# A change to a kernel

A Trainium2 kernel in raw Bass for eight cores. Each change is traced through the code before it is run; then its result is given, and at the end why.

## The inputs

From the reference program:

~~~python
D_MODEL = 2048
BATCH = 2
SEQ = 8192
DEPTH = 1
CHUNK = 128
A_HEADS = 8
A_WIDTH = D_MODEL
A_HEAD_DIM = A_WIDTH // A_HEADS
B_WIDTH = D_MODEL
CONV_WIDTH = 3
N_BRANCH = 2
DN_ALPHA = (2.0 * DEPTH) ** 0.25
DN_BETA = (8.0 * DEPTH) ** -0.25
LN_EPS = 1e-5
IN_WIDTHS = (A_WIDTH, A_WIDTH, A_WIDTH, B_WIDTH, B_WIDTH, B_WIDTH, B_WIDTH, D_MODEL, D_MODEL)
IN_COLS = 3 * A_WIDTH + 4 * B_WIDTH + N_BRANCH * D_MODEL
def setup_inputs(seed: int = 0) -> dict:
    key = jax.random.key(seed)
    ks = jax.random.split(key, 16)
    nrm = jax.random.normal
    x = nrm(ks[0], (BATCH, SEQ, D_MODEL), jnp.float32)
    w_in = nrm(ks[1], (DEPTH, D_MODEL, IN_COLS), jnp.float32) * D_MODEL ** -0.5
    b_gate = 0.02 * nrm(ks[2], (DEPTH, N_BRANCH * D_MODEL), jnp.float32)
    ln_v_g = 1.0 + 0.02 * nrm(ks[3], (DEPTH, A_WIDTH), jnp.float32)
    ln_v_b = 0.02 * nrm(ks[4], (DEPTH, A_WIDTH), jnp.float32)
    w_s = nrm(ks[5], (DEPTH, A_HEADS, CHUNK, CHUNK), jnp.float32) * (0.5 * CHUNK ** -0.5)
    b_s = 1.0 + 0.02 * nrm(ks[6], (DEPTH, A_HEADS, CHUNK), jnp.float32)
    conv_w = nrm(ks[7], (DEPTH, CONV_WIDTH, B_WIDTH), jnp.float32) * CONV_WIDTH ** -0.5
    conv_b = 0.02 * nrm(ks[8], (DEPTH, B_WIDTH), jnp.float32)
    w_oa = nrm(ks[9], (DEPTH, A_WIDTH, D_MODEL), jnp.float32) * (A_WIDTH ** -0.5 * DN_BETA)
    w_ob = nrm(ks[10], (DEPTH, B_WIDTH, D_MODEL), jnp.float32) * (B_WIDTH ** -0.5 * DN_BETA)
    w_out = nrm(ks[11], (DEPTH, D_MODEL, D_MODEL), jnp.float32) * (D_MODEL ** -0.5 * DN_BETA)
    ln_g = 1.0 + 0.02 * nrm(ks[12], (DEPTH, D_MODEL), jnp.float32)
    ln_b = 0.02 * nrm(ks[13], (DEPTH, D_MODEL), jnp.float32)
    return {"x": x, "w_in": w_in, "b_gate": b_gate, "ln_v_g": ln_v_g, "ln_v_b": ln_v_b,
            "w_s": w_s, "b_s": b_s, "conv_w": conv_w, "conv_b": conv_b,
            "w_oa": w_oa, "w_ob": w_ob, "w_out": w_out, "ln_g": ln_g, "ln_b": ln_b}
~~~

## The kernel

This version passes the check below. Parts that the changes do not touch are left out, as marked.

~~~python
import numpy as np
import concourse.bass as bass
import concourse.mybir as mybir
from concourse.bass_utils import run_bass_kernel_spmd
F32 = mybir.dt.float32
BF16 = mybir.dt.bfloat16
U8 = mybir.dt.uint8
ALU = mybir.AluOpType
AF = mybir.ActivationFunctionType
N_CORES = 8
D = 2048
KC = D // 128
SEQ = 8192
TOK = 2048
HALO = 2
LN_EPS = 1e-5
DN_ALPHA = 2.0 ** 0.25
NV = 8
NSLAB = 8 + 64 + 32
NQ = 160
NCH = TOK // 128
TILES = ((1, 1), (1, 0), (0, 1), (0, 0))
def q_u(h, tp): return 4 * h + 2 * tp
def q_z(h, tp): return 4 * h + 2 * tp + 1
def q_b(j, m, tp): return 32 + 8 * j + 2 * m + tp
def q_g(s, tp): return 96 + 2 * s + tp if s < 13 else 122 + 3 * tp + s - 13
def q_o(tp, pr, b, r): return 128 + 16 * tp + 4 * pr + 2 * b + r
def w_uz(h, m): return NV + 2 * h + m
def w_b(j, m): return NV + 16 + 4 * j + m
def w_g(s): return NV + 48 + s
def w_o(q): return NV + 64 + q - 128
SLAB_OF = [0] * NQ
SIDE_OF = [0] * NQ
# ... lines 34 to 48 left out
FIRST_Q = {w: SLAB_OF.index(w) for w in range(NV, NSLAB)}
LAST_Q = {w: NQ - 1 - SLAB_OF[::-1].index(w) for w in range(NV, NSLAB)}
V_ITEMS = [[(0, 0), (0, 1), (1, 0), (1, 1), (0, 2), (0, 3), (1, 2), (1, 3)]] + [[divmod(i, 4) for i in range(8)]] * 15
def v_head(g, hh): return 2 * (g // 4) + hh
def v_done(h): return 8 * (4 * (h // 2) + 3) + (8 if h % 2 else 4)
def mx_tiles(h, tp): return [4 * (4 * (h // 2) + 2 * tp + t) + 2 * (h % 2) + dh for t in range(2) for dh in range(2)]
LOAD_AT = {w: LAST_Q[w - 3] + 1 if w - 3 >= NV else 0 for w in range(NV + 2, NSLAB)}
SUMS_AT = {w: LAST_Q[w - 2] + 1 if w - 2 >= NV else 0 for w in range(NV + 1, NSLAB)}
W_OWN = w_g(15)
SUMS_AT[W_OWN] = FIRST_Q[W_OWN] - 1
def sums_of(w): return 2 if w == W_OWN else w % 2
DG = [(c, n) for p in range(2) for c in range(4) for n in (2 * p, 2 * p + 1)]
DG += [(c, n) for c in range(4, NCH) for n in range(4)]
NXY = 6
def build_program():
    nc = bass.Bass("TRN2", target_bir_lowering=False)
    xT_d = nc.dram_tensor("xT", [16, 128, 2048], F32, kind="ExternalInput").ap()
    xh_d = nc.dram_tensor("xh", [128, 32], F32, kind="ExternalInput").ap()
    xtok_d = nc.dram_tensor("xtok", [TOK, D], F32, kind="ExternalInput").ap()
    w_v_d = nc.dram_tensor("w_v", [8, 128, 4096], F32, kind="ExternalInput").ap()
    w_q_d = nc.dram_tensor("w_q", [64, 128, 4096], F32, kind="ExternalInput").ap()
    w_o_d = nc.dram_tensor("w_o", [16, 128, 4096], F32, kind="ExternalInput").ap()
    w_out_d = nc.dram_tensor("w_out", [4, 128, 8192], F32, kind="ExternalInput").ap()
    wsT_d = nc.dram_tensor("wsT", [128, 8 * 128], F32, kind="ExternalInput").ap()
    bs_t = nc.dram_tensor("bs", [8, 128], F32, kind="ExternalInput")
    pp_d = nc.dram_tensor("pp", [128, 128], F32, kind="ExternalInput").ap()
    lng_t = nc.dram_tensor("lng", [1, D], F32, kind="ExternalInput")
    lnb_t = nc.dram_tensor("lnb", [1, D], F32, kind="ExternalInput")
    out_d = nc.dram_tensor("out", [TOK, D], F32, kind="ExternalOutput").ap()
    mx_d = nc.dram_tensor("mx_s", [16, 128, 4, 512], F32).ap()
    y_d = nc.dram_tensor("y_s", [4, 128, 6, 8, 512], BF16).ap()
    g_d = nc.dram_tensor("g_s", [32, 128, 4, 512], F32).ap()
    wo_s = nc.dram_tensor("wo_s", [16, 128, 4096], BF16).ap()
    wf_s = nc.dram_tensor("wf_s", [4, 128, 8192], BF16).ap()
    mg_d = nc.dram_tensor("mg_s", [4, 128, 16, 512], BF16).ap()
    XB = 57344
    RAW_O = 2 * XB
    R2_O = RAW_O + 3 * 8192
    T_O = R2_O + 32768
    PP_O = T_O + 36864
    ST_O = PP_O + 576
    XH_O = ST_O + 2048
    ARENA = XH_O + 64
    assert ARENA <= 212000, ARENA
    arena = nc.alloc_sbuf_tensor("arena", [128, ARENA], U8)
    ps = nc.alloc_psum_tensor("ps", [128, 8, 512], F32)
    def view(off, nbytes, dt, pattern=None, **kw):
        v = arena[:, off:off + nbytes].bitcast(dt)
        if pattern is not None:
            v = v.rearrange(pattern, **kw)
        return v
    XR = [[view(s * XB + b * 8192, 8192, BF16, "p (k t) -> p k t", k=8) for b in range(7)] for s in range(2)]
    XRX = [[view(s * XB + b * 8192, 8192, BF16, "p (h k t) -> p k h t", h=2, k=8) for b in range(7)] for s in range(2)]
    XRF = [[view(s * XB + b * 8192, 8192, BF16) for b in range(7)] for s in range(2)]
    XTRA = [[view(R2_O + s * 16384 + b * 8192, 8192, BF16) for b in range(2)] for s in range(2)]
    def xplain(tp, par, j):
        if par == j:
            return XRF[tp][par]
        return XTRA[tp][0] if par == 0 else XTRA[tp][1]
    RAW = [view(RAW_O + i * 8192, 8192, BF16) for i in range(3)]
    SUMS_O = (R2_O, R2_O + 10240, T_O + 26624)
    SUMS = [view(o, 10240, BF16, "p (s k c) -> p s k c", s=5, k=8) for o in SUMS_O]
    SUMF = [view(o, 10240, BF16, "p (s f) -> p s f", s=5) for o in SUMS_O]
    S2 = [view(R2_O + 20480 + i * 2048, 2048, F32) for i in range(2)]
    TE = view(R2_O + 24576, 2048, F32)
    GB = view(R2_O + 26624, 2048, F32)
    GV = [view(T_O + i * 1024, 1024, F32) for i in range(12)]
    VH = [view(T_O + 12288 + i * 512, 512, BF16) for i in range(16)]
    CC = view(T_O + 20480, 8192, F32, "p (k t) -> p k t", k=16)
    WSB = view(T_O + 28672, 2048, BF16, "p (h t) -> p h t", h=8)
    MX = [view(T_O + 30720 + i * 2048, 2048, F32) for i in range(3)]
    MXB = view(T_O, 8192, F32, "p (s t) -> p s t", s=4)
    UB = view(T_O + 12288, 8192, F32, "p (s t) -> p s t", s=4)
    YS = view(T_O + 20512, 8192, BF16, "p (s t) -> p s t", s=8)
    SZ = [view(T_O + 30720 + i * 2048, 2048, F32) for i in range(2)]
    HB = [view(T_O + i * 8200, 8200, F32) for i in range(2)]
    TMP = view(T_O + 16400, 4096, F32)
    HBH = view(T_O, 16400, F32, "p (c t) -> p c t", c=2)[:, :, 0:2]
    GT = [view(T_O + i * 8192, 8192, F32, "p (s t) -> p s t", s=4) for i in range(2)]
    OG = [[view(T_O + (1 - b) * 16384 + r * 8192, 8192, F32, "p (s t) -> p s t", s=4) for r in range(2)] for b in range(2)]
    MGT = [view(o, 4096, BF16, "p (c t f) -> p c t f", c=2, t=2) for o in (T_O + 32768, R2_O + 28672)]
    WO = [view((n // 2) * XB + (n % 2) * 16384, 16384, BF16, "p (k n) -> p k n", k=KC) for n in range(4)]
    WOF = [view((n // 2) * XB + (n % 2) * 16384, 16384, BF16) for n in range(4)]
    MGS = [view(s * XB + 32768, 16384, BF16, "p (k t) -> p k t", k=KC) for s in range(2)]
    XY = [view(RAW_O + i * 8192, 8192, F32) for i in (2, 0, 3, 1, 4, 5)]
    LNG = view(T_O, 8192, F32)
    LNB = view(T_O + 8192, 8192, F32)
    PP = view(PP_O, 512, F32)
    STAT = view(ST_O, 2048, F32)
    XHS = STAT[:, 160:164]
    XHALO = view(XH_O, 64, BF16, "p (k t) -> p k t", k=KC)
    S_WSF = view(16384, 4096, F32, "p (h t) -> p h t", h=8)
    S_WSF2 = view(16384, 4096, F32)
    S_BS = view(20480, 4096, F32, "p (h t) -> p h t", h=8)
    S_ONE = view(24576, 512, F32)
    NHALF = STAT[:, 128:136]
    EPS_AP = STAT[:, 144:145]
    def pp_lnvg(dc): return PP[:, dc:dc + 1]
    def pp_lnvb(dc): return PP[:, 16 + dc:16 + dc + 1]
    def pp_convw(k, g): return PP[:, 32 + k * 16 + g:32 + k * 16 + g + 1]
    def pp_convb(g): return PP[:, 80 + g:80 + g + 1]
    def pp_bgate(i): return PP[:, 96 + i:96 + i + 1]
    def mv_of(g): return STAT[:, 32 + (g % 2) * 16:48 + (g % 2) * 16].rearrange("p (c t) -> p c t", c=8)
    def rs_of(g): return STAT[:, 64 + (g % 2) * 16:72 + (g % 2) * 16]
    def ve_of(g): return STAT[:, 96 + (g % 2) * 16:104 + (g % 2) * 16]
    def last_blocks(): return [XY[(NCH - 1) % NXY][:, n * 512:(n + 1) * 512] for n in range(4)]
    def d_base(c): return 192 + (c % 6) * 48
    def b21(q): return ps[:, 4 * (q % 2), :]
    def b12(q): return ps[:, 4 * (q % 2) + 1, :]
    def b11(q): return ps[:, 4 * (q % 2) + 2, :]
    def b22(q): return ps[:, 4 * (q % 2) + 3, :]
    def bank(q, k): return (b22, b21, b12, b11)[k](q)
    def plain(w, i, j): return RAW[w % 3].rearrange("p (j i k c) -> p j i k c", j=2, i=2, k=8)[:, j, i]
    def plainf(w, i, j): return RAW[w % 3].rearrange("p (j i f) -> p j i f", j=2, i=2)[:, j, i]
    s_wc = nc.alloc_semaphore("s_wc")
    s_set = nc.alloc_semaphore("s_set")
    s_setp = nc.alloc_semaphore("s_setp")
    s_ones = nc.alloc_semaphore("s_ones")
    s_tri = nc.alloc_semaphore("s_tri")
    s_pp = nc.alloc_semaphore("s_pp")
    s_wsd = nc.alloc_semaphore("s_wsd")
    s_bsd = nc.alloc_semaphore("s_bsd")
    s_xh = nc.alloc_semaphore("s_xh")
    s_x = [nc.alloc_semaphore("s_x%d" % i) for i in range(8)]
    s_raw = [nc.alloc_semaphore("s_raw%d" % i) for i in range(3)]
    s_v = nc.alloc_semaphore("s_v")
    s_gv = nc.alloc_semaphore("s_gv")
    s_dv = nc.alloc_semaphore("s_dv")
    s_rs = nc.alloc_semaphore("s_rs")
    s_mp = nc.alloc_semaphore("s_mp")
    s_mx = nc.alloc_semaphore("s_mx")
    s_mxs = [nc.alloc_semaphore("s_mxs%d" % i) for i in range(3)]
    s_xs = nc.alloc_semaphore("s_xs")
    s_ws = nc.alloc_semaphore("s_ws")
    s_q = nc.alloc_semaphore("s_q")
    s_st = nc.alloc_semaphore("s_st")
    s_s2 = nc.alloc_semaphore("s_s2")
    s_con = nc.alloc_semaphore("s_con")
    s_mxl = nc.alloc_semaphore("s_mxl")
    s_um = nc.alloc_semaphore("s_um")
    s_y = nc.alloc_semaphore("s_y")
    s_yn = nc.alloc_semaphore("s_yn")
    s_y2 = nc.alloc_semaphore("s_y2")
    s_ys = nc.alloc_semaphore("s_ys")
    s_hp = nc.alloc_semaphore("s_hp")
    s_ha = nc.alloc_semaphore("s_ha")
    s_hd = nc.alloc_semaphore("s_hd")
    s_tm = nc.alloc_semaphore("s_tm")
    s_cv = nc.alloc_semaphore("s_cv")
    s_gs = [nc.alloc_semaphore("s_gs%d" % i) for i in range(2)]
    s_yb = [[nc.alloc_semaphore("s_yb%d_%d" % (s, b)) for b in range(7)] for s in range(2)]
    s_og = [[[nc.alloc_semaphore("s_og%d_%d_%d" % (b, r, k)) for k in range(4)] for r in range(2)] for b in range(2)]
    s_mg = nc.alloc_semaphore("s_mg")
    s_ms = [[nc.alloc_semaphore("s_ms%d_%d" % (r, t)) for t in range(2)] for r in range(2)]
    s_wo = [nc.alloc_semaphore("s_wo%d" % i) for i in range(4)]
    s_ml = [nc.alloc_semaphore("s_ml%d" % i) for i in range(2)]
    s_ln = nc.alloc_semaphore("s_ln")
    s_xy = [nc.alloc_semaphore("s_xy%d" % i) for i in range(NXY)]
    s_d = nc.alloc_semaphore("s_d")
    s_res = nc.alloc_semaphore("s_res")
    s_bn = nc.alloc_semaphore("s_bn")
    s_ag = nc.alloc_semaphore("s_ag")
    s_sd = nc.alloc_semaphore("s_sd")
    s_rc = nc.alloc_semaphore("s_rc")
    s_nm = nc.alloc_semaphore("s_nm")
    s_lg = nc.alloc_semaphore("s_lg")
    s_lz = nc.alloc_semaphore("s_lz")
    s_lb = nc.alloc_semaphore("s_lb")
    s_out = [nc.alloc_semaphore("s_out%d" % i) for i in range(NXY)]
    def dv_st(g, c): return 25 * g + 2 * c + 1
    def dv_mv(g, c): return 25 * g + 2 * c + 2
    def dv_ve(g): return 25 * g + 17
    def dv_vh(g, c): return 25 * g + 18 + c
    def y_uz(h, tp): return 2 * h + tp
    def y_b(j, tp): return 16 + 2 * j + tp
    def run_pe(e):
        def raw(w):
            e.wait_ge(s_raw[w % 3], 16 * (w // 3 + 1))
        def product(out, lhs, rhs, more=False):
            for k in range(8):
                m = e.matmul(out, lhs[:, k], rhs[:, k], start=(k == 0 and not more), stop=(k == 7), skip_group_check=more)
            m.then_inc(s_q, 1)
        def v_group(g):
            tp, t = divmod(g % 4, 2)
            for i, (hh, c) in enumerate(V_ITEMS[g]):
                n = 8 * g + i
                h = v_head(g, hh)
                wv = RAW[h % 3].rearrange("p (k c) -> p k c", k=KC)
                if c == 0:
                    raw(h)
                if g < 4 and hh == 0 and c % 2 == 0:
                    e.wait_ge(s_x[2 * g + c // 2], 32)
                if n >= 4:
                    e.wait_ge(s_gv, n - 3)
                for k in range(KC):
                    xk = xplain(tp, k % 2, t).rearrange("p (h k t) -> p h k t", h=2, k=8)
                    m = e.matmul(ps[:, n % 4, 0:256], xk[:, c // 2, k // 2, (c % 2) * 128:(c % 2 + 1) * 128], wv[:, k, :],
                                 start=(k == 0), stop=(k == KC - 1))
                m.then_inc(s_v, 1)
        def mix(g):
            for i in range(4):
                hh, dh = divmod(i, 2)
                h = v_head(g, hh)
                e.wait_ge(s_dv, dv_vh(g, V_ITEMS[g].index((hh, 3))))
                if g > 0:
                    e.wait_ge(s_mx, 4 * (g - 1) + i + 1)
                else:
                    e.wait_ge(s_set, 18)
                for c4 in range(4):
                    m = e.matmul(ps[:, 4 + i, c4 * 128:(c4 + 1) * 128], VH[(g % 2) * 8 + hh * 4 + c4][:, dh * 128:(dh + 1) * 128],
                                 WSB[:, h, :], start=True, stop=True)
                m.then_inc(s_mp, 1)
        def halo_rows(q, w):
            for i in range(2):
                for k in range(KC):
                    m = e.matmul(b22(q)[:, 2 * i:2 * i + 2], plain(w, i, k % 2)[:, k // 2, :], XHALO[:, k, :], start=(k == 0), stop=(k == KC - 1))
            m.then_inc(s_hp, 1)
        def quad(q):
            w, s = SLAB_OF[q], SIDE_OF[q]
            j, ph = divmod(q - 32, 8)
            first_halo = 32 <= q < 96 and ph == 0
            second_halo = 32 <= q < 96 and ph == 2
            ysrc = 16 * ((q - 128) // 16 + 1) if q >= 128 else 0
            mov = XR[s] if q >= 128 else XRX[s]
            raw(w)
            e.wait_ge(s_ws, 5 * (w - NV) + 1)
            if q == 0:
                e.wait_ge(s_xs, 10)
            if first_halo or second_halo:
                if j == 0 and first_halo:
                    e.wait_ge(s_xh, 16)
                e.wait_ge(s_con, 4 * (q - 2) + 1)
                halo_rows(q, w)
            if q >= 2:
                e.wait_ge(s_con, 4 * (q - 2) + 2)
            else:
                e.wait_ge(s_gv, 125) if q == 0 else e.wait_ge(s_mx, 61)
            if ysrc:
                e.wait_ge(s_yb[s][0], ysrc)
            product(b21(q), SUMS[sums_of(w)][:, 1], mov[0])
            if q >= 2:
                e.wait_ge(s_con, 4 * (q - 2) + 3)
            else:
                e.wait_ge(s_gv, 126) if q == 0 else e.wait_ge(s_mx, 62)
            if ysrc:
                e.wait_ge(s_yb[s][3], ysrc)
            product(b12(q), plain(w, 0, 0), mov[3])
# ... lines 296 to 330 left out
        for half in range(2):
            e.matmul(ps[:, 4 + half, :], S_ONE, S_WSF2[:, half * 512:(half + 1) * 512], start=True, stop=True).then_inc(s_setp, 1)
        for g in range(1, 16):
            v_group(g)
# ... lines 335 to 339 left out
        for dg, (c, n) in enumerate(DG):
            tb = c // 4
            if c == 0 or (c % 4 == 0 and n == 0):
                e.wait_ge(s_ml[tb % 2], 16 * (tb // 2 + 1))
                if c == 0:
# ... lines 345 to 349 left out
            for k in range(KC):
                m = e.matmul(ps[:, dg % 8, :], MGS[tb % 2][:, k, (c % 4) * 128:(c % 4 + 1) * 128], WO[n][:, k, :],
                             start=(k == 0), stop=(k == KC - 1))
            m.then_inc(s_d, 1)
    def run_act(e):
        def second(q):
            e.wait_ge(s_q, 7 * q + 1)
            if q >= 2:
                e.wait_ge(s_st, 6 * (q - 2) + 1)
            e.activation(out=S2[q % 2], in_=b21(q), func=AF.Copy).then_inc(s_s2, 1)
        def tile_done(q, k):
            e.wait_ge(s_st, 6 * q + (3, 4, 5, 6)[k])
        def store_mg(u, r, t):
            tp, pr = divmod(u, 4)
            ee = 2 * pr + r
            e.wait_ge(s_mg, 4 * (2 * u + r) + (3 if t else 4))
            e.dma_start(out=mg_d[tp * 2 + t][:, 2 * ee:2 * ee + 2, :], in_=MGT[r][:, :, t, :]).then_inc(s_ms[r][t], 16)
        def last_tap(j, tp, c):
            cv = 2 * (2 * j + tp) + 1 - c
            e.wait_ge(s_con, 4 * q_b(j, 1, tp) + (2 if c else 4))
            e.wait_ge(s_cv, 2 * cv)
            e.activation(out=TMP, in_=HB[c][:, 2 + tp * 1024:1026 + tp * 1024], func=AF.Identity,
                         bias=pp_convb(2 * j + c), scale=pp_convw(2, 2 * j + c)).then_inc(s_tm, 1)
        for n in range(128):
            e.wait_ge(s_v, n + 1)
            if n >= 12:
                e.wait_ge(s_dv, dv_vh((n - 12) // 8, (n - 12) % 8))
            e.activation(out=GV[n % 12], in_=ps[:, n % 4, 0:256], func=AF.Gelu_apprx_tanh).then_inc(s_gv, 1)
        for h in range(8):
            for tp in range(2):
# ... lines 380 to 416 left out
                    last_tap(j, 0, 0)
                last_tap(j, tp, 1)
            second(q_b(j, 2, 0))
            last_tap(j, 1, 0)
            second(q_b(j, 2, 1))
            for tp in range(2):
                n = y_b(j, tp)
                q = q_b(j, 3, tp)
                second(q)
                for k in range(4):
                    tile_done(q, k)
                    e.wait_ge(s_y, 4 * n + k - 1)
                    e.activation(out=SZ[k % 2], in_=bank(q, k), func=AF.Silu).then_inc(s_con, 1)
        for q in range(96, 128):
            s = SLAB_OF[q] - w_g(0)
            i = q - 96
            second(q)
            for k, (c, t) in enumerate(TILES):
                tile_done(q, k)
                if k == 0:
                    e.wait_ge(s_y, 128)
                    e.wait_ge(s_gs[i % 2], 16 * (i // 2))
                e.activation(out=GT[i % 2][:, 2 * c + t, :], in_=bank(q, k), func=AF.Sigmoid,
                             bias=pp_bgate((s % 2) * 16 + (s // 2) * 2 + c)).then_inc(s_con, 1)
        for q in range(128, NQ):
            second(q)
            if q > 130 and (q - 1) // 2 % 2:
                u, r = (q - 129) // 4, (q - 1) % 2
                for t in (1, 0):
                    store_mg(u, r, t)
        for t in (1, 0):
            store_mg(7, 1, t)
        for c in range(NCH):
            so = d_base(c)
            e.wait_ge(s_ag, c + 1)
            if c >= 6:
                e.wait_ge(s_rc, 2 * (c - 6) + 1)
            e.activation(out=STAT[:, so + 28:so + 29], in_=STAT[:, so + 25:so + 26], func=AF.Sqrt, bias=EPS_AP).then_inc(s_sd, 1)
            e.wait_ge(s_rc, 2 * c + 2)
            for blk in [XY[c % NXY]] if c < NCH - 1 else last_blocks():
                e.activation(out=blk, in_=blk, func=AF.Identity, bias=STAT[:, so + 31:so + 32],
                             scale=STAT[:, so + 30:so + 31]).then_inc(s_nm, 1)
        for n in (1, 3):
            e.wait_ge(s_lz, n + 1)
            e.dma_start(out=out_d[(NCH - 1) * 128:, n * 512:(n + 1) * 512], in_=last_blocks()[n]).then_inc(s_out[(NCH - 1) % NXY], 16)
    def run_dve(e):
        def xsum(tp, b):
            i, j, op = {2: ((0, 0), (1, 1), ALU.add), 3: ((0, 1), (1, 1), ALU.subtract), 4: ((1, 0), (0, 0), ALU.subtract),
                        5: ((0, 0), (0, 1), ALU.add), 6: ((1, 0), (1, 1), ALU.add)}[b]
            for t in range(4):
                e.wait_ge(s_x[tp * 4 + t], 32)
            e.tensor_tensor(out=XRF[tp][b], in0=xplain(tp, *i), in1=xplain(tp, *j), op=op).then_inc(s_xs, 1)
        def wsum(w, i):
            k, (ai, aj), (bi, bj), op, used = ((1, (1, 0), (1, 1), ALU.add, 1), (0, (0, 0), (1, 1), ALU.add, 3),
                                               (3, (1, 0), (0, 0), ALU.subtract, 4), (2, (0, 0), (0, 1), ALU.add, 6),
                                               (4, (0, 1), (1, 1), ALU.subtract, 7))[i]
            if i == 0:
                e.wait_ge(s_raw[w % 3], 16 * (w // 3 + 1))
            if w == NV:
                e.wait_ge(s_v, 8 * 14)
            elif w == NV + 1:
                e.wait_ge(s_v, 128)
            elif w == W_OWN:
                e.wait_ge(s_ys, 16 * 32)
            else:
                e.wait_ge(s_q, 7 * LAST_Q[w - 2] + used)
            e.tensor_tensor(out=SUMF[sums_of(w)][:, k], in0=plainf(w, ai, aj), in1=plainf(w, bi, bj), op=op).then_inc(s_ws, 1)
        def begin(q):
            for w in range(NV + 1, NSLAB):
                if SUMS_AT[w] == q:
                    for i in range(5):
                        wsum(w, i)
        def t32(q):
            e.wait_ge(s_s2, q + 1)
            e.wait_ge(s_q, 7 * q + 2)
            e.tensor_tensor(out=TE, in0=b12(q), in1=S2[q % 2], op=ALU.subtract).then_inc(s_st, 1)
        def t321(q):
            e.wait_ge(s_st, 6 * q + 1)
            e.wait_ge(s_q, 7 * q + 3)
            e.tensor_tensor(out=TE, in0=TE, in1=b11(q), op=ALU.add).then_inc(s_st, 1)
        def d22(q):
            e.wait_ge(s_st, 6 * q + 2)
            e.wait_ge(s_q, 7 * q + 4)
            e.tensor_tensor(out=b22(q), in0=TE, in1=b22(q), op=ALU.add).then_inc(s_st, 1)
        def c22(q):
            t32(q)
            t321(q)
            d22(q)
        def g21(q):
            e.wait_ge(s_q, 7 * q + 5)
            e.tensor_tensor(out=GB, in0=TE, in1=b21(q), op=ALU.add).then_inc(s_st, 1)
        def g12(q):
            e.wait_ge(s_st, 6 * q + 4)
            e.wait_ge(s_q, 7 * q + 6)
            e.tensor_tensor(out=GB, in0=GB, in1=b12(q), op=ALU.subtract).then_inc(s_st, 1)
        def c11(q):
            e.wait_ge(s_st, 6 * q + 5)
            e.wait_ge(s_q, 7 * q + 7)
            e.tensor_tensor(out=b11(q), in0=GB, in1=b11(q), op=ALU.add).then_inc(s_st, 1)
        def mix_out(g, tiles):
            for i in tiles:
                n = 4 * g + i
                dc = 2 * v_head(g, i // 2) + i % 2
                e.wait_ge(s_mp, n + 1)
                if n >= 3:
                    e.wait_ge(s_mxs[n % 3], 16 * (n // 3))
                e.scalar_tensor_tensor(out=MX[n % 3].rearrange("p (c t) -> p c t", c=4),
                                       in0=ps[:, 4 + i, :].rearrange("p (c t) -> p c t", c=4), scalar=pp_lnvg(dc),
                                       in1=CC[:, dc, :].unsqueeze(1).broadcast_to([128, 4, 128]),
                                       op0=ALU.mult, op1=ALU.add).then_inc(s_mx, 1)
        def y_slot(k): return (1, 7, 6, 0)[k]
        def y_tile(n, k, qz, a):
            e.wait_ge(s_con, 4 * qz + k + 1)
            if k == 0 and n > 0:
                e.wait_ge(s_ys, 16 * n)
            e.tensor_tensor(out=YS[:, y_slot(k), :], in0=a, in1=SZ[k % 2], op=ALU.mult).then_inc(s_y, 1)
        def y_sums(n):
            e.wait_ge(s_y, 4 * n + 4)
            e.tensor_tensor(out=YS[:, 2, :], in0=YS[:, 6, :], in1=YS[:, 1, :], op=ALU.subtract).then_inc(s_yn, 1)
            e.tensor_tensor(out=YS[:, 3, :], in0=YS[:, 7, :], in1=YS[:, 0, :], op=ALU.subtract).then_inc(s_yn, 1)
            e.tensor_tensor(out=YS[:, 4, :], in0=YS[:, 0, :], in1=YS[:, 6, :], op=ALU.add).then_inc(s_yn, 1)
            e.tensor_tensor(out=YS[:, 5, :], in0=YS[:, 7, :], in1=YS[:, 1, :], op=ALU.add).then_inc(s_yn, 1)
        def y_sum11(br, tp, q):
            for b in range(2):
                e.wait_ge(s_yb[br][b], 16 * (tp + 1))
            e.wait_ge(s_q, 7 * q + 3)
            e.tensor_tensor(out=XRF[br][2], in0=XRF[br][0], in1=XRF[br][1], op=ALU.add).then_inc(s_y2, 1)
        def conv_of(j, tp, c): return 2 * (2 * j + tp) + 1 - c
        def conv1(j, tp, c):
            cv, o = conv_of(j, tp, c), tp * 1024
            e.wait_ge(s_tm, cv + 1)
            if tp == 0:
                e.wait_ge(s_hd, j + 1)
            e.scalar_tensor_tensor(out=TMP, in0=HB[c][:, o + 1:o + 1025], scalar=pp_convw(1, 2 * j + c), in1=TMP,
                                   op0=ALU.mult, op1=ALU.add).then_inc(s_cv, 1)
        def conv0(j, tp, c):
            cv, o = conv_of(j, tp, c), tp * 1024
            e.wait_ge(s_cv, 2 * cv + 1)
            e.scalar_tensor_tensor(out=HB[c][:, o:o + 1024], in0=HB[c][:, o:o + 1024], scalar=pp_convw(0, 2 * j + c), in1=TMP,
                                   op0=ALU.mult, op1=ALU.add).then_inc(s_cv, 1)
# ... lines 557 to 559 left out
        for g in range(16):
            MV, RS, VE = mv_of(g), rs_of(g), ve_of(g)
# ... lines 562 to 573 left out
            if g >= 2:
                e.wait_ge(s_mp, 4 * (g - 1))
            for c, (hh, c4) in enumerate(V_ITEMS[g]):
                e.tensor_scalar(out=VH[(g % 2) * 8 + hh * 4 + c4], in0=GV[(8 * g + c) % 12], scalar1=MV[:, c, 0:1], scalar2=RS[:, c:c + 1],
                                op0=ALU.subtract, op1=ALU.mult).then_inc(s_dv, 1)
            if g > 0:
                mix_out(g - 1, (3,))
            if g == 0:
# ... lines 582 to 586 left out
                for dc in range(16):
                    h = dc // 2
                    e.scalar_tensor_tensor(out=CC[:, dc, :], in0=ps[:, 4 + h // 4, (h % 4) * 128:(h % 4 + 1) * 128], scalar=pp_lnvb(dc),
                                           in1=S_BS[:, h, :], op0=ALU.mult, op1=ALU.add).then_inc(s_set, 1)
                e.wait_ge(s_set, 18)
# ... lines 592 to 596 left out
        for h in range(8):
            for tp in range(2):
# ... lines 599 to 616 left out
                for k, (c, t) in enumerate(TILES):
                    e.wait_ge(s_um, 4 * n + k + 1)
                    y_tile(n, k, q, UB[:, 2 * c + t, :])
                    if k == 0:
                        g12(q)
                    elif k == 1:
                        c11(q)
                y_sums(n)
        def h_tile(j, tp, k):
            c, t = TILES[k]
            q = q_b(j, 1, tp)
            hb = HB[c][:, 2 + tp * 1024 + t * 512:514 + tp * 1024 + t * 512]
            if k == 0:
                e.wait_ge(s_con, 4 * q_b(j, 0, tp) + 4)
            e.wait_ge(s_st, 6 * q + 3 + k)
            e.tensor_tensor(out=hb, in0=hb, in1=bank(q, k), op=ALU.mult).then_inc(s_con, 1)
        def bb_tile(j, tp, k):
            c, t = TILES[k]
            q = q_b(j, 2, tp)
            cvt = HB[c][:, tp * 1024 + t * 512:512 + tp * 1024 + t * 512]
            e.wait_ge(s_st, 6 * q + 3 + k)
            e.wait_ge(s_cv, 4 * (2 * j + tp) + (2 if c else 4))
            e.tensor_tensor(out=cvt, in0=cvt, in1=bank(q, k), op=ALU.mult).then_inc(s_con, 1)
        def yb_tile(j, tp, k):
            c, t = TILES[k]
            e.wait_ge(s_con, 4 * q_b(j, 2, tp) + k + 1)
            y_tile(y_b(j, tp), k, q_b(j, 3, tp), HB[c][:, tp * 1024 + t * 512:512 + tp * 1024 + t * 512])
# ... lines 644 to 753 left out
        for q in range(128, NQ):
# ... lines 755 to 760 left out
            for k, (c, t) in enumerate(TILES):
                if k == 1:
                    g21(q)
                elif k == 2:
                    g12(q)
                elif k == 3:
                    c11(q)
                e.wait_ge(s_st, 6 * q + 3 + k)
                e.wait_ge(s_og[b][r][k], 16 * (u + 1))
                og = OG[b][r][:, 2 * c + t, :]
                e.tensor_tensor(out=og, in0=og, in1=bank(q, k), op=ALU.mult).then_inc(s_con, 1)
        def scale_shift(c):
            so = d_base(c)
            e.wait_ge(s_sd, c + 1)
            e.reciprocal(out=STAT[:, so + 30:so + 31], in_=STAT[:, so + 28:so + 29]).then_inc(s_rc, 1)
            e.wait_ge(s_rc, 2 * c + 1)
            e.scalar_tensor_tensor(out=STAT[:, so + 31:so + 32], in0=STAT[:, so + 24:so + 25], scalar=-1.0,
                                   in1=STAT[:, so + 30:so + 31], op0=ALU.mult, op1=ALU.mult).then_inc(s_rc, 1)
        def gain(c):
            if c == 0:
                e.wait_ge(s_ln, 32)
            e.wait_ge(s_nm, c + 1)
            e.tensor_tensor(out=XY[c % NXY], in0=XY[c % NXY], in1=LNG, op=ALU.mult).then_inc(s_lg, 1)
        closed = []
        for dg, (c, n) in enumerate(DG):
            so = d_base(c)
            blk = XY[c % NXY][:, n * 512:(n + 1) * 512]
            e.wait_ge(s_xy[c % NXY], 16 * (c // NXY + 1))
            e.wait_ge(s_d, dg + 1)
            e.scalar_tensor_tensor(out=blk, in0=blk, scalar=float(DN_ALPHA), in1=ps[:, dg % 8, :], op0=ALU.mult,
                                   op1=ALU.add).then_inc(s_res, 1)
            e.wait_ge(s_res, dg + 1)
            if c >= 6 and n == 0:
                e.wait_ge(s_nm, c - 5)
            e.bn_stats(out=STAT[:, so + n * 6:so + (n + 1) * 6], in_=blk).then_inc(s_bn, 1)
            if closed and n in (0, 2) and closed[-1][1] == 0:
                scale_shift(closed[-1][0])
                closed[-1][1] = 1
            elif closed and n in (1, 3) and closed[-1][1] == 1:
                gain(closed[-1][0])
                closed[-1][1] = 2
            if n == 3:
                e.wait_ge(s_bn, dg + 1)
                e.bn_aggr(out=STAT[:, so + 24:so + 26], in_=STAT[:, so:so + 24]).then_inc(s_ag, 1)
                closed.append([c, 0])
        scale_shift(NCH - 1)
        for n, blk in enumerate(last_blocks()):
            e.wait_ge(s_nm, NCH + n)
            e.tensor_tensor(out=blk, in0=blk, in1=LNG[:, n * 512:(n + 1) * 512], op=ALU.mult).then_inc(s_lg, 1)
            e.wait_ge(s_lg, NCH + n)
            e.tensor_tensor(out=blk, in0=blk, in1=LNB[:, n * 512:(n + 1) * 512], op=ALU.add).then_inc(s_lz, 1)
    def run_pool(e):
        def load_slab(w):
            if w == NV + 64:
                e.wait_ge(s_wc, 16 * 24)
            src = w_v_d[w] if w < NV else w_q_d[w - NV] if w < NV + 64 else wo_s[(w - NV - 64) % 16]
            e.dma_start(out=RAW[w % 3], in_=src).then_inc(s_raw[w % 3], 16)
        def load_x(tp, j, half):
            for par in range(2):
                dst = xplain(tp, par, j)[:, half * 2048:(half + 1) * 2048]
                src = xT_d[((tp * 2 + j) * 2 + half) * 2 + par]
                e.dma_start(out=dst, in_=src).then_inc(s_x[tp * 4 + j * 2 + half], 16)
        def begin(q):
            for w in range(NV + 2, NSLAB):
                if LOAD_AT[w] == q:
                    if w == NV + 2:
                        e.wait_ge(s_v, 128)
                    else:
                        e.wait_ge(s_q, 7 * (LAST_Q[w - 3] + 1))
                    load_slab(w)
        load_slab(0)
        load_x(0, 0, 0)
        load_slab(1)
        load_x(0, 0, 1)
        load_x(0, 1, 0)
        load_x(0, 1, 1)
        load_x(1, 0, 0)
        load_x(1, 0, 1)
        load_x(1, 1, 0)
        load_x(1, 1, 1)
        load_slab(2)
        e.dma_start(out=XHALO, in_=xh_d.rearrange("p (k t) -> p k t", k=KC)).then_inc(s_xh, 16)
        e.wait_ge(s_wsd, 16)
        e.affine_select(out=S_WSF, in_=S_WSF, pattern=[[0, 8], [1, 128]], compare_op=ALU.is_ge, fill=0.0, base=0,
                        channel_multiplier=-1).then_inc(s_tri, 1)
        for g in range(16):
            for w in range(3, NV + 2):
                if (v_done(w - 3) - 1) // 8 == g:
                    e.wait_ge(s_v, v_done(w - 3))
                    load_slab(w)
            e.wait_ge(s_dv, dv_ve(g))
            e.tensor_tensor(out=rs_of(g), in0=ve_of(g), in1=NHALF[:, 0:8], op=ALU.pow).then_inc(s_rs, 1)
        for h in range(8):
            for tp in range(2):
                n = y_uz(h, tp)
                q = q_u(h, tp)
                begin(q)
                e.wait_ge(s_mxl, 16 * (n + 1))
                for k, (c, t) in enumerate(TILES):
                    u = UB[:, 2 * c + t, :]
                    e.wait_ge(s_con, 4 * q + k + 1)
                    e.tensor_tensor(out=u, in0=u, in1=MXB[:, 2 * c + t, :], op=ALU.mult).then_inc(s_um, 1)
                begin(q + 1)
        for q in range(32, 128):
            begin(q)
            if 34 <= q < 82 and q % 2 == 0:
                i = (q - 34) // 2
                e.wait_ge(s_q, 7 * q)
                if i < 16:
                    e.dma_start(out=wo_s[i], in_=w_o_d[i]).then_inc(s_wc, 16)
                else:
                    n, half = divmod(i - 16, 2)
                    e.dma_start(out=wf_s[n][:, half * 4096:(half + 1) * 4096],
                                in_=w_out_d[n][:, half * 4096:(half + 1) * 4096]).then_inc(s_wc, 16)
        for q in range(128, NQ):
            u, b, r = (q - 128) // 4, (q // 2) % 2, q % 2
            begin(q)
            if q == 158:
                e.wait_ge(s_q, 7 * 158)
                for n in range(2):
                    e.dma_start(out=WOF[n], in_=wf_s[n]).then_inc(s_wo[n], 16)
            if b == 1:
                for k, (c, t) in enumerate(TILES):
                    e.wait_ge(s_con, 4 * q + k + 1)
                    if k < 2 and u > 0:
                        e.wait_ge(s_ms[r][t], 16 * u)
                    e.tensor_tensor(out=MGT[r][:, c, t, :], in0=OG[0][r][:, 2 * c + t, :], in1=OG[1][r][:, 2 * c + t, :],
                                    op=ALU.add).then_inc(s_mg, 1)
        e.wait_ge(s_q, 7 * NQ)
        for n in range(2, 4):
            e.dma_start(out=WOF[n], in_=wf_s[n]).then_inc(s_wo[n], 16)
        e.wait_ge(s_ln, 32)
        for c in range(NCH - 1):
            e.wait_ge(s_lg, c + 1)
            e.tensor_tensor(out=XY[c % NXY], in0=XY[c % NXY], in1=LNB, op=ALU.add).then_inc(s_lb, 1)
    def run_sp(e):
        e.dma_start(out=PP, in_=pp_d).then_inc(s_pp, 16)
        e.wait_ge(s_x[0], 32)
        e.dma_start(out=S_WSF, in_=wsT_d.rearrange("p (h t) -> p h t", h=8)).then_inc(s_wsd, 16)
        e.dma_start(out=S_BS, in_=bass.AP(bs_t, 0, [[0, 128], [128, 8], [1, 128]])).then_inc(s_bsd, 16)
        def store_mx(g):
            tp, t = divmod(g % 4, 2)
            for i in range(4):
                n = 4 * g + i
                e.wait_ge(s_mx, n + 1)
                e.dma_start(out=mx_d[y_uz(v_head(g, i // 2), tp)][:, 2 * (i % 2) + t, :], in_=MX[n % 3]).then_inc(s_mxs[n % 3], 16)
        def load_mx(n):
            h, tp = divmod(n, 2)
            for i in mx_tiles(h, tp):
                e.wait_ge(s_mxs[i % 3], 16 * (i // 3 + 1))
            if n > 0:
                e.wait_ge(s_um, 4 * n)
            else:
                e.wait_ge(s_dv, dv_vh(15, 7))
            e.dma_start(out=MXB, in_=mx_d[n]).then_inc(s_mxl, 16)
        def store_y(n):
            e.wait_ge(s_yn, 4 * (n + 1))
            br, m = divmod(n, 16)
            i, tp = divmod(m, 2)
            e.dma_start(out=y_d[br * 2 + tp][:, :, i, :], in_=YS[:, 0:6, :]).then_inc(s_ys, 16)
        def gate_at(w, ee, tp): return q_g(2 * ee + w, tp) - 96
        Y_ORDER = ((0, 1), (3, 2), (5, 4), (1, 6), (4, 5), (6, 7))
        def load_y(br, tp, q, at):
            b, used = Y_ORDER[at]
            e.wait_ge(s_ys, 16 * (16 * br + 14 + tp + 1))
            e.wait_ge(s_q, 7 * q + used)
            e.dma_start(out=XR[br][b], in_=y_d[br * 2 + tp][:, b if b < 2 else b - 1]).then_inc(s_yb[br][b], 16)
        def load_og(b, r, k, u):
            tp, pr = divmod(u, 4)
            c, t = TILES[k]
            i = gate_at(b, 2 * pr + r, tp)
            e.wait_ge(s_gs[i % 2], 16 * (i // 2 + 1))
            e.dma_start(out=OG[b][r][:, 2 * c + t], in_=g_d[i][:, 2 * c + t]).then_inc(s_og[b][r][k], 16)
        def load_xy(c):
            e.dma_start(out=XY[c % NXY], in_=xtok_d[c * 128:(c + 1) * 128, :]).then_inc(s_xy[c % NXY], 16)
        for g in range(15):
            store_mx(g)
        load_mx(0)
        store_mx(15)
        for n in range(16):
            if n < 15:
                load_mx(n + 1)
            store_y(n)
        for n in range(16, 32):
            store_y(n)
        for q in range(96, 128):
            i = q - 96
            e.wait_ge(s_con, 4 * q + 4)
# ... lines 949 to 971 left out
        for u in range(8):
# ... lines 973 to 985 left out
            for r in range(2):
                for k in range(4):
                    e.wait_ge(s_mg, 4 * (2 * u + r) + k + 1)
                    load_og(0, r, k, u + 1)
                if u == 3 and r == 0:
                    load_y(1, 1, 143, 0)
                    load_y(1, 1, 143, 1)
                elif u == 3:
                    for at in range(2, 6):
                        load_y(1, 1, 143, at)
# ... lines 996 to 1030 left out
        def _(e):
            run_pe(e)
        @block.scalar
        def _(e):
            run_act(e)
        @block.vector
        def _(e):
            run_dve(e)
        @block.gpsimd
        def _(e):
            run_pool(e)
        @block.sync
        def _(e):
            run_sp(e)
    return nc
_NC_CACHE = {}
def _get_program():
    if "nc" not in _NC_CACHE:
        _NC_CACHE["nc"] = build_program()
    return _NC_CACHE["nc"]
def _prepare(x, w_in, b_gate, ln_v_g, ln_v_b, w_s, b_s, conv_w, conv_b, w_oa, w_ob, w_out, ln_g, ln_b,
             cores=range(N_CORES)):
    x = np.asarray(x, dtype=np.float32)
    f = lambda a: np.ascontiguousarray(np.asarray(a, dtype=np.float32))
    w_in0 = f(w_in[0])
    w_v = f(w_in0[:, D:2 * D].reshape(16, 128, 8, 256).transpose(2, 1, 0, 3)).reshape(8, 128, 4096)
    def quad_slabs(w):
        return w.reshape(8, 2, 128, -1, 2, 128).transpose(3, 2, 1, 4, 0, 5).reshape(-1, 128, 4096)
    parts = [quad_slabs(w_in0[:, m * D:(m + 1) * D]) for m in range(9)]
    w_q = [parts[m][h] for h in range(8) for m in (0, 2)]
    w_q += [parts[3 + m][j] for j in range(8) for m in range(4)]
    w_q += [parts[7 + s % 2][s // 2] for s in range(16)]
    w_q = f(np.stack(w_q))
    oa, ob = quad_slabs(f(w_oa[0])), quad_slabs(f(w_ob[0]))
    w_o = f(np.stack([(oa, ob)[b][2 * pr + r] for pr in range(4) for b in range(2) for r in range(2)]))
    w_out0 = f(f(w_out[0]).reshape(16, 128, 4, 512).transpose(2, 1, 0, 3)).reshape(4, 128, 8192)
    wsT = f(np.transpose(np.asarray(w_s[0], np.float32), (2, 0, 1)).reshape(128, 8 * 128))
    bs = f(b_s[0])
    pp = np.zeros((128, 128), np.float32)
    pp[:, 0:16] = np.asarray(ln_v_g[0], np.float32).reshape(16, 128).T
    pp[:, 16:32] = np.asarray(ln_v_b[0], np.float32).reshape(16, 128).T
    cw = np.asarray(conv_w[0], np.float32)
    for k in range(3):
        pp[:, 32 + k * 16:48 + k * 16] = cw[k].reshape(16, 128).T
    pp[:, 80:96] = np.asarray(conv_b[0], np.float32).reshape(16, 128).T
    pp[:, 96:128] = np.asarray(b_gate[0], np.float32).reshape(32, 128).T
    lng = f(np.asarray(ln_g[0], np.float32).reshape(1, D))
    lnb = f(np.asarray(ln_b[0], np.float32).reshape(1, D))
    in_maps = []
    for c in cores:
        b = c // (SEQ // TOK)
        s0 = (c % (SEQ // TOK)) * TOK
        xs = x[b, s0:s0 + TOK, :]
        xT = f(xs.reshape(8, 256, 8, 2, 128).transpose(0, 3, 4, 2, 1)).reshape(16, 128, 2048)
        xh = np.zeros((128, 16, HALO), np.float32)
        if s0 > 0:
            xh[:] = x[b, s0 - HALO:s0, :].reshape(HALO, 16, 128).transpose(2, 1, 0)
        in_maps.append({
            "xT": xT, "xh": xh.reshape(128, 32), "xtok": np.ascontiguousarray(xs), "w_v": w_v, "w_q": w_q, "w_o": w_o,
            "w_out": w_out0, "wsT": wsT, "bs": bs, "pp": pp, "lng": lng, "lnb": lnb,
        })
    return in_maps
def kernel(x, w_in, b_gate, ln_v_g, ln_v_b, w_s, b_s, conv_w, conv_b, w_oa, w_ob, w_out, ln_g, ln_b):
    in_maps = _prepare(x, w_in, b_gate, ln_v_g, ln_v_b, w_s, b_s, conv_w, conv_b, w_oa, w_ob, w_out, ln_g, ln_b)
    nc = _get_program()
    res = run_bass_kernel_spmd(nc, in_maps, core_ids=list(range(N_CORES)))
    out = np.empty((2, SEQ, D), np.float32)
    for c in range(N_CORES):
        b = c // (SEQ // TOK)
        s0 = (c % (SEQ // TOK)) * TOK
        out[b, s0:s0 + TOK, :] = res.results[c]["out"]
    return out
~~~

## The check

Each version is built for the chip and then run in the instruction-level simulator with its race detector on. The run must end, and the outputs must be finite and agree with the reference within bounds. A version can fail by a data race, a semaphore race, a deadlock, NaN or inf, wrong values, a read of memory that it has not written, or a refusal by the build. The simulator fills memory that was never written with NaN and refuses most reads of bytes that still belong to an earlier tile.

## Change 1, to the kernel above

~~~diff
--- before.py
+++ after.py
@@ -98,7 +98,7 @@
             v = v.rearrange(pattern, **kw)
         return v
     XR = [[view(s * XB + b * 8192, 8192, BF16, "p (k t) -> p k t", k=8) for b in range(7)] for s in range(2)]
-    XRX = [[view(s * XB + b * 8192, 8192, BF16, "p (h k t) -> p k h t", h=2, k=8) for b in range(7)] for s in range(2)]
+    XRX = [[view(s * XB + b * 8192, 8192, BF16, "p (h k t) -> p k h t", h=4, k=8) for b in range(7)] for s in range(2)]
     XRF = [[view(s * XB + b * 8192, 8192, BF16) for b in range(7)] for s in range(2)]
     XTRA = [[view(R2_O + s * 16384 + b * 8192, 8192, BF16) for b in range(2)] for s in range(2)]
     def xplain(tp, par, j):
@@ -169,6 +169,7 @@
     s_wsd = nc.alloc_semaphore("s_wsd")
     s_bsd = nc.alloc_semaphore("s_bsd")
     s_xh = nc.alloc_semaphore("s_xh")
+    s_xc = [nc.alloc_semaphore("s_xc%d" % i) for i in range(4)]
     s_x = [nc.alloc_semaphore("s_x%d" % i) for i in range(8)]
     s_raw = [nc.alloc_semaphore("s_raw%d" % i) for i in range(3)]
     s_v = nc.alloc_semaphore("s_v")
@@ -236,13 +237,15 @@
                 wv = RAW[h % 3].rearrange("p (k c) -> p k c", k=KC)
                 if c == 0:
                     raw(h)
-                if g < 4 and hh == 0 and c % 2 == 0:
+                if g == 0 and hh == 0:
+                    e.wait_ge(s_xc[c], 32)
+                elif g < 4 and hh == 0 and c % 2 == 0:
                     e.wait_ge(s_x[2 * g + c // 2], 32)
                 if n >= 4:
                     e.wait_ge(s_gv, n - 3)
                 for k in range(KC):
-                    xk = xplain(tp, k % 2, t).rearrange("p (h k t) -> p h k t", h=2, k=8)
-                    m = e.matmul(ps[:, n % 4, 0:256], xk[:, c // 2, k // 2, (c % 2) * 128:(c % 2 + 1) * 128], wv[:, k, :],
+                    xk = xplain(tp, k % 2, t).rearrange("p (h k t) -> p h k t", h=4, k=8)
+                    m = e.matmul(ps[:, n % 4, 0:256], xk[:, c, k // 2, :], wv[:, k, :],
                                  start=(k == 0), stop=(k == KC - 1))
                 m.then_inc(s_v, 1)
         def mix(g):
@@ -464,7 +467,10 @@
             i, j, op = {2: ((0, 0), (1, 1), ALU.add), 3: ((0, 1), (1, 1), ALU.subtract), 4: ((1, 0), (0, 0), ALU.subtract),
                         5: ((0, 0), (0, 1), ALU.add), 6: ((1, 0), (1, 1), ALU.add)}[b]
             for t in range(4):
-                e.wait_ge(s_x[tp * 4 + t], 32)
+                if tp == 0:
+                    e.wait_ge(s_xc[t], 32)
+                if tp * 4 + t >= 2:
+                    e.wait_ge(s_x[tp * 4 + t], 32)
             e.tensor_tensor(out=XRF[tp][b], in0=xplain(tp, *i), in1=xplain(tp, *j), op=op).then_inc(s_xs, 1)
         def wsum(w, i):
             k, (ai, aj), (bi, bj), op, used = ((1, (1, 0), (1, 1), ALU.add, 1), (0, (0, 0), (1, 1), ALU.add, 3),
@@ -815,6 +821,10 @@
                 e.wait_ge(s_wc, 16 * 24)
             src = w_v_d[w] if w < NV else w_q_d[w - NV] if w < NV + 64 else wo_s[(w - NV - 64) % 16]
             e.dma_start(out=RAW[w % 3], in_=src).then_inc(s_raw[w % 3], 16)
+        def load_xc(c):
+            for par in range(2):
+                e.dma_start(out=xplain(0, par, 0)[:, c * 1024:(c + 1) * 1024],
+                            in_=xT_d[(c // 2) * 2 + par][:, (c % 2) * 1024:(c % 2 + 1) * 1024]).then_inc(s_xc[c], 16)
         def load_x(tp, j, half):
             for par in range(2):
                 dst = xplain(tp, par, j)[:, half * 2048:(half + 1) * 2048]
@@ -829,9 +839,11 @@
                         e.wait_ge(s_q, 7 * (LAST_Q[w - 3] + 1))
                     load_slab(w)
         load_slab(0)
-        load_x(0, 0, 0)
+        load_xc(0)
+        load_xc(1)
         load_slab(1)
-        load_x(0, 0, 1)
+        load_xc(2)
+        load_xc(3)
         load_x(0, 1, 0)
         load_x(0, 1, 1)
         load_x(1, 0, 0)
@@ -1081,7 +1093,7 @@
         b = c // (SEQ // TOK)
         s0 = (c % (SEQ // TOK)) * TOK
         xs = x[b, s0:s0 + TOK, :]
-        xT = f(xs.reshape(8, 256, 8, 2, 128).transpose(0, 3, 4, 2, 1)).reshape(16, 128, 2048)
+        xT = f(xs.reshape(8, 2, 128, 8, 2, 128).transpose(0, 4, 5, 1, 3, 2)).reshape(16, 128, 2048)
         xh = np.zeros((128, 16, HALO), np.float32)
         if s0 > 0:
             xh[:] = x[b, s0 - HALO:s0, :].reshape(HALO, 16, 128).transpose(2, 1, 0)
~~~

### Trace

1. The diff, hunk by hunk.
 - `XRX`: the block view changes from `h=2` to `h=4`, still `k=8`, over 8192 bytes of BF16.
 - Semaphores: four new ones, `s_xc[0..3]`.
 - `v_group`: for g = 0 and hh = 0 the wait is on `s_xc[c]`; the stationary operand index becomes `xk[:, c, k // 2, :]`.
 - `xsum`: for tp = 0 it waits on `s_xc[t]`, and on `s_x` only from index 2 up.
 - `load_xc(c)`: a new Pool function, two DMAs per c into `xplain(0, par, 0)`.
 - Pool issue order: `load_x(0, 0, 0)` and `load_x(0, 0, 1)` are replaced by `load_xc(0)` to `load_xc(3)`.
 - `_prepare`: `xT` gets a new inner order.
 The hunks in `run_pe`, `run_dve` and `run_pool` are printed; parts of `run_pe`, `run_act`, `run_dve` and `run_sp` are left out.

2. View shape. 8192 bytes of BF16 are 4096 elements. With h=4, k=8, t is 128. `XRX[s][b]` is then `[128, 8, 4, 128]`, and `rhs[:, k]` in `product` is `[128, 4, 128]`, 512 moving columns. This is within one bank, and the partition stays in dim 0. Column h*128 + t is token 0 to 511 in order, the same order as two runs of 256. The shape is legal.

3. Does the data layout agree with the view? `xs.reshape(8, 2, 128, 8, 2, 128)` has axes (256-token tile, half of it, token, k, parity, partition). The transpose (0, 4, 5, 1, 3, 2) gives (tile, parity, partition, half, k, token). Reshaped, row tile*2 + parity holds `[128, 2048]` with offset half*1024 + k*128 + token. In `load_x` the row `((tp * 2 + j) * 2 + half) * 2 + par` is tile*2 + parity, and its 2048 elements go to offset half*2048. Within the block, h = 2*half + inner half at h*1024. This is exactly the h=4 order, so it closes.

4. `load_xc(c)` by hand. c = 0: destination 0:1024, source `xT_d[0 + par][:, 0:1024]`, tokens 0 to 127. c = 1: destination 1024:2048, source row 0 + par, 1024:2048, tokens 128 to 255. c = 3: destination 3072:4096, source row 2 + par, 1024:2048, tokens 384 to 511. All four quarters of `xplain(0, 0, 0)` and `xplain(0, 1, 0)` are written once. They cast F32 to BF16 and are issued from Pool, where the Trainium skill's DMA page puts casts. Closed.

5. Product operand. Formerly chunk c read h = c // 2 and columns (c % 2)*128; now it reads h = c whole. Both name tokens c*128 to c*128 + 127. For tp = 0, t = 1 and for tp = 1 the blocks were filled by `load_x` in the same order. Values agree.

6. PE waits. `V_ITEMS[0]` meets (0,0), (0,1), then (1,0), (1,1), then (0,2), (0,3). Each hh = 0 item waits for `s_xc[c]` at 32, two DMAs of 16, all that this semaphore ever gets. hh = 1 items follow the hh = 0 item of the same c in the same stream. For g = 1, c = 0 and 2 wait on `s_x[2]` and `s_x[3]`; for g = 3 on `s_x[6]` and `s_x[7]`. Each still gets 32 from `load_x`. The DMA page's warning about a shared semaphore does not bite, since the wait asks for the whole total of both DMAs.

7. DVE waits. For tp = 0, t runs 0 to 3: all four `s_xc` are waited for, plus `s_x[2]` and `s_x[3]`. For tp = 1, `s_x[4]` to `s_x[7]`. Every block that `xsum` reads is covered, and neither `s_x[0]` nor `s_x[1]` is asked for here.

8. Who else asked for the semaphores that lost their source? `s_x` index `tp * 4 + j * 2 + half` gives 0 for `load_x(0, 0, 0)` and 1 for `load_x(0, 0, 1)`. Both calls are gone from the Pool list, which now starts `load_xc(0)`, `load_xc(1)`, slab 1, `load_xc(2)`, `load_xc(3)`, `load_x(0, 1, 0)`. The first remaining call increments `s_x[2]`. No printed line increments `s_x[0]` any more.
 On the SP side the second statement of `run_sp` reads `e.wait_ge(s_x[0], 32)`, directly after the `PP` load. No hunk touches it. Its value stays 0.

9. Does anything free SP? The wait is unconditional and stands before `S_WSF`'s DMA, so `s_wsd` never reaches 16 and `s_bsd` gets nothing. Pool, after its loads and `XHALO`, meets `e.wait_ge(s_wsd, 16)` before `affine_select` and stops. `s_tri` is never raised. Pool then never reaches its `g` loop, so `rs_of(0)` is never computed and `s_rs` stays 0.
 On PE, `mix(0)` needs `s_dv` at `dv_vh(0, ...)`, at least 18, and `s_set` at 18. `s_set` comes after the constants `CC`, which read `S_BS`, never loaded. The Vector lines between are left out in part, but the SP wait does not depend on them.

10. Could another failure come earlier? Before the stop, PE runs the first value products on slabs 0 to 2 with fully waited operands, ACT writes `GV[0]` to `GV[11]` at most, and the Pool loads write distinct blocks. `S_WSF` lies in another place: at 16384 it is block 2 of set 0, outside the quarters loaded. `xsum` writes blocks 2 to 6 of set 0; its place among the setup lines is left out, and the diff only replaces waits for the same bytes. No race is visible from the new accesses.

11. Finding. The layout change, new loads and rewritten waits are consistent. The orphaned wait in `run_sp` on `s_x[0]` is certain on every schedule: the SP queue stops at its second statement, and Pool, Vector and PE follow. The expected outcome is a hang, found as a deadlock.

Verdict before the run: it deadlocks (chance of passing: 3 in 100).

### Result

The version deadlocked.

~~~text
DeadlockException: Deadlock detected!
simulate(): machine quiescent with 5 timeline(s) still parked — deadlock:
  Core 0: SP is stuck at I-24965 (EventSemaphore, just before kernel.py:911): s_x0 (Sem113) is 0 and must be >= 32. Nothing found on this core adds to it.
  Core 0: ACT is stuck at I-15417 (EventSemaphore, just before kernel.py:380): s_v (Sem124) is 8 and must be >= 9. PE I-206 (Matmult, kernel.py:248) would add 1, but comes 22 instructions after I-184, where PE is stuck; 119 more instructions would add to it.
  Core 0: DVE is stuck at I-17647 (EventSemaphore, just before kernel.py:583): s_rs (Sem127) is 0 and must be >= 1. PL I-24343 (TensorTensor, kernel.py:864) would add 1, but comes 3 instructions after I-24340, where PL is stuck; 15 more instructions would add to it.
  Core 0: PE is stuck at I-184 (EventSemaphore, just before kernel.py:335): s_tri (Sem104) is 0 and must be >= 1. PL I-24341 (TensorScalarAffineSelect, kernel.py:856) would add 1, but comes 1 instruction after I-24340, where PL is stuck.
  Core 0: PL is stuck at I-24340 (EventSemaphore, just before kernel.py:856): s_wsd (Sem106) is 0 and must be >= 16. SP I-24966 (DMACopy, kernel.py:911) would add 16, but comes 1 instruction after I-24965, where SP is stuck.
~~~

## Trying a fix

Steps 8 and 9 found it: SP's wait just before `kernel.py:911` is `e.wait_ge(s_x[0], 32)`, the message's Sem113 at 0. The repair can name a semaphore still raised for that first load. `s_xc[1]` reaches 32 from `load_xc(1)`, the second quarter of the old 256-token load.

~~~diff
--- before.py
+++ after.py
@@ -908,5 +908,5 @@
     def run_sp(e):
         e.dma_start(out=PP, in_=pp_d).then_inc(s_pp, 16)
-        e.wait_ge(s_x[0], 32)
+        e.wait_ge(s_xc[1], 32)
         e.dma_start(out=S_WSF, in_=wsT_d.rearrange("p (h t) -> p h t", h=8)).then_inc(s_wsd, 16)
         e.dma_start(out=S_BS, in_=bass.AP(bs_t, 0, [[0, 128], [128, 8], [1, 128]])).then_inc(s_bsd, 16)
~~~

`load_xc(1)` gives `s_xc[1]` two increments of 16 and stands before Pool's wait on `s_wsd`, so SP, Pool, DVE and PE should follow in turn. `S_WSF` and `S_BS` lie outside the x quarters, so waiting on `s_xc[1]` adds no hazard. No other printed wait names `s_x[0]` or `s_x[1]`; a left-out one, or a left-out reader of the old block order, is the remaining risk. Chance of passing: 93 in 100.

The patched version passed the check.

The pass confirms that the orphaned wait was the fault; the patched version was not run on a chip. The patch cures it and keeps the whole change; `s_xc[0]` would also serve. The `S_WSF` and `S_BS` loads do not need the old wait's cover of tokens 0 to 127. The try's "second quarter of the old 256-token load" is false: it is the second half, a quarter of the 512-token block.

## Why change 1 failed

A wait stays satisfiable only while increments that reach its value remain. The rule comes from the code, and the message confirms it. Before the change, the two DMAs of `load_x(0, 0, 0)` protected the wait in `run_sp`. A chip would hang too: the Trainium skill's page on hangs names unsatisfiable semaphore waits as a usual cause (not run).

The trace in hindsight. The trace's forecast was right, by the real cause. Steps 8 and 9 decided it, and both hold on that point.

Two details are false, and the verdict does not turn on either. Step 10 has PE run products on slabs 0 to 2, but `v_head` gives only heads 0 and 1 for g = 0 to 3, so PE reads at most slabs 0 and 1 before it stops. Step 8 starts the Pool list at `load_xc(0)`, though `load_slab(0)` stands before it. The "at least 18" of step 9 is a loose bound: `dv_vh(0, 0)` is 18, but the (0, 3) item is sixth in `V_ITEMS[0]`, so the first wait of `mix(0)` asks for 23.

Step 9 named `mix(0)` as PE's block; the message shows PE parked earlier, on `s_tri`, whose wait is in left-out lines. Step 10 left the place of `xsum` open for the same reason. The patched version's pass agrees, in the simulator, with what steps 3 to 7 say of the layout and the new loads, though no run tested those hunks alone.

To carry over. When a change moves loads from one semaphore to another, list every wait on the old semaphore in every engine's program, including functions the diff does not touch, and check that each still has increments that reach its value.
